# A change to a kernel

A Trainium2 kernel in raw Bass. Each change is traced through the code before it is run; then its result is given, and at the end why.

## The inputs

From the reference program:

~~~python
D_MODEL = 1024
BATCH = 1
SEQ = 256
DEPTH = 2
DEC_BATCH = 8
DEC_SEQ = 8
PAST_LEN = 2048
PAGE_SIZE = 128
MIX_WIDTH = D_MODEL
A_WIDTH = MIX_WIDTH // 2
B_WIDTH = MIX_WIDTH - A_WIDTH
CHUNK_A = 128
A_HEADS = 4
A_HEAD_DIM = A_WIDTH // A_HEADS
B_EXPAND = 128
B_HEADS = B_WIDTH // B_EXPAND
B_DK = B_EXPAND
B_DV = B_WIDTH // B_HEADS
B_QK = B_HEADS * B_DK
CHUNK_B = 64
IN_COLS = 2 * A_WIDTH + 2 * B_QK + 2 * B_WIDTH
SPLITS = [A_WIDTH, 2 * A_WIDTH, 2 * A_WIDTH + B_QK, 2 * A_WIDTH + 2 * B_QK, 2 * A_WIDTH + 2 * B_QK + B_WIDTH]
D_FF = 2816
N_EXPERTS = 8
TOP_K = 2
N_DENSE = (DEPTH + 1) // 2
N_MOE = DEPTH // 2
ALPHA = (2.0 * DEPTH) ** 0.25
BETA = (8.0 * DEPTH) ** -0.25
LN_EPS = 1e-5
RMS_EPS = 1e-6
kernel_name = "hymba_gmlp_hgrn2_deepnorm_adaln_moe_step"
_drawn_inputs = setup_inputs
def setup_inputs(seed: int = 0) -> dict:
    key = jax.random.key(seed)
    ks = jax.random.split(key, 32)
    def nrm(k, shape, scale):
        return jax.random.normal(k, shape, jnp.float32) * scale
    d = D_MODEL
    gate_offset = jnp.concatenate([jnp.zeros((2 * d,), jnp.float32), jnp.ones((d,), jnp.float32),
                                   jnp.zeros((2 * d,), jnp.float32), jnp.ones((d,), jnp.float32)])
    return {
        'x_prompt': nrm(ks[0], (BATCH, SEQ, d), 1.0),
        'x_sample': nrm(ks[1], (DEC_BATCH, DEC_SEQ, d), 1.0),
        'state_hgrn': nrm(ks[2], (DEPTH, DEC_BATCH, B_HEADS, B_DK, B_DV), 0.5),
        'c_prompt': nrm(ks[3], (BATCH, d), 1.0),
        'c_sample': nrm(ks[4], (DEC_BATCH, d), 1.0),
        'w_ada': nrm(ks[5], (DEPTH, d, 6 * d), 0.2 * d ** -0.5),
        'b_ada': nrm(ks[6], (DEPTH, 6 * d), 0.02) + gate_offset,
        'w_in': nrm(ks[7], (DEPTH, d, IN_COLS), d ** -0.5),
        'w_out': nrm(ks[8], (DEPTH, MIX_WIDTH, d), BETA * MIX_WIDTH ** -0.5),
        'a_ln_w': 1.0 + nrm(ks[9], (DEPTH, A_WIDTH), 0.02),
        'a_ln_b': nrm(ks[10], (DEPTH, A_WIDTH), 0.02),
        'a_ws': nrm(ks[11], (DEPTH, A_HEADS, CHUNK_A, CHUNK_A), CHUNK_A ** -0.5),
        'a_bs': 1.0 + nrm(ks[12], (DEPTH, A_HEADS, CHUNK_A), 0.02),
        'lb_logits': nrm(ks[13], (DEPTH, B_QK), 0.5),
        'b_norm_w': 1.0 + nrm(ks[14], (DEPTH, B_DV), 0.02),
        'ln1_w': 1.0 + nrm(ks[15], (DEPTH, d), 0.02),
        'ln1_b': nrm(ks[16], (DEPTH, d), 0.02),
        'ln2_w': 1.0 + nrm(ks[17], (DEPTH, d), 0.02),
        'ln2_b': nrm(ks[18], (DEPTH, d), 0.02),
        'w_ff_gate': nrm(ks[19], (N_DENSE, d, D_FF), d ** -0.5),
        'w_ff_up': nrm(ks[20], (N_DENSE, d, D_FF), d ** -0.5),
        'w_ff_down': nrm(ks[21], (N_DENSE, D_FF, d), BETA * D_FF ** -0.5),
        'w_router': nrm(ks[22], (N_MOE, d, N_EXPERTS), d ** -0.5),
        'e_gate': nrm(ks[23], (N_MOE, N_EXPERTS, d, D_FF), d ** -0.5),
        'e_up': nrm(ks[24], (N_MOE, N_EXPERTS, d, D_FF), d ** -0.5),
        'e_down': nrm(ks[25], (N_MOE, N_EXPERTS, D_FF, d), BETA * D_FF ** -0.5),
    }
def setup_inputs(seed=0):
    import zlib
    import numpy as np
    out = dict(_drawn_inputs(seed))
    spreads = {}
    factors = {'a_ln_w': 8.018, 'a_ln_b': 8.204, 'a_bs': 4.836, 'b_norm_w': 6.038}
    for name, (base, spread) in spreads.items():
        noise = np.random.default_rng([zlib.crc32(name.encode()), seed]).standard_normal(out[name].shape)
        drawn = base * np.exp(spread * noise) if base else spread * noise
        out[name] = __import__('jax').numpy.asarray(drawn.astype(out[name].dtype))
    for name, factor in factors.items():
        out[name] = (out[name] * factor).astype(out[name].dtype)
    return out
~~~

## The kernel

This version passes the check below. Parts that the changes do not touch are left out, as marked.

~~~python
from contextlib import ExitStack
import concourse.bass as bass
from concourse import mybir
ALU = mybir.AluOpType
ACT = mybir.ActivationFunctionType
AX = mybir.AxisListType
F32 = mybir.dt.float32
F32R = mybir.dt.float32r
I32 = mybir.dt.int32
P = 128
class Signal:
    def __init__(self, sem, per=1, base=0):
        self.sem, self.per, self.base = sem, per, base
    def at(self, turn, i=0):
        return turn * self.per + (self.base + i + 1)
def hybrid_trunk(nc, x_prompt, x_sample, state_hgrn, c_prompt, c_sample, w_ada, b_ada, w_in, w_out,
# ... lines 17 to 19 left out
    D = x_prompt.shape[2]
    TP = x_prompt.shape[1]
    NB, DS = x_sample.shape[0], x_sample.shape[1]
    TS = NB * DS
    T = TP + TS
    DEPTH = w_ada.shape[0]
    KD = D // P
    H = a_ws.shape[1]
    AW = H * P
    NE = w_router.shape[2]
# ... lines 30 to 32 left out
    NM = 6 * KD
    NC = 1 + NB
    TILES = [(0, P), (P, P), (TP, TS)]
    NT = len(TILES)
    VTILES = [(0, 0, P), (1, P, P), (2, TP, TS)]
# ... lines 38 to 40 left out
    CW = 256
# ... lines 42 to 47 left out
    WIN_ORDER = [6, 7, 4, 5, 8, 9, 2, 3, 0, 1, 10, 11]
    ADA_A = 2 * KD * P // CW
    NADA = 6 * D // CW
# ... lines 51 to 58 left out
    NEB = len(EB)
    parts = [w // CW for _, w in EB]
    MOE_ORDER = []
# ... lines 62 to 73 left out
    MOE_AT = {key: i for i, key in enumerate(MOE_ORDER)}
    NR = len(MOE_ORDER)
# ... lines 76 to 97 left out
    order = [("ada", i) for i in range(8)] + [("w", 0), ("w", 1), ("ada", 8)]
# ... lines 99 to 110 left out
    assert sorted(i for k, i in order if k == "ada") == list(range(NALL))
# ... lines 112 to 118 stand in the diff
            s = key[1] % 2 if key[0] == "w" else 2 + key[1] % 4
        else:
            if key == turned[0]:
# ... lines 122 to 130 left out
    with ExitStack() as ctx:
        def sb(name, shape, dt=F32, c=ctx):
            return c.enter_context(nc.sbuf_tensor(name, shape, dt))
        def signal(name, per=1, base=0):
            return Signal(ctx.enter_context(nc.semaphore(name)), per, base)
# ... lines 136 to 138 left out
        xT = sb("xT", [P, KD, T])
        ident = sb("ident", [P, P])
# ... lines 141 to 147 left out
        eps = sb("eps", [P, 3])
# ... lines 149 to 153 left out
        fold = sb("fold", [P, KD, NC])
        warm = sb("warm", [P, 1])
        modT = sb("modT", [P, NM, NC])
        wide = sb("wide", [P, 2 * CW])
# ... lines 158 to 163 stand in the diff
        act_hi = sb("act_hi", [P, KD, T], F32R, c=mixer)
# ... lines 165 to 167 left out
        with ExitStack() as c1:
# ... lines 169 to 176 left out
            S = sb("S", [P, H, T], c=c1)
# ... lines 178 to 198 left out
            ms, rs = vmv, vstat
# ... lines 200 to 205 stand in the diff
                lnx = sb("lnx", [P, 4, T], c=cx)
# ... lines 207 to 212 stand in the diff
            aa2 = sb("aa", [P, 2, 512], c=c2)
            sil, aa = (a[:].rearrange("p c n -> p (c n)")[:, 0:2 * T] for a in (sil2, aa2))
            lg = sb("lg", [P, 8, NT, NE], c=c2)
            cmp = sb("cmp", [P, 2, NT, NE, NE], c=c2)
            red = sb("red", [P, 8, NT], c=c2)
# ... lines 218 to 228 stand in the diff
                xg1 = [sb("xg1_hi", [P, KD, 2 * P], F32R, c=c4), sb("xg1_lo", [P, KD, 2 * P], F32R, c=c4)]
            dT_hi, dT_lo = ([a[:, 0:2 * T].rearrange("p (j t) -> p j t", t=T) for a in pair]
                            for pair in ((y_hi, tok_hi[:, 0, :]), (y_lo, tok_hi[:, 1, :])))
        with ExitStack() as c3:
            xtok = sb("xtok", [P, NT, D], c=c3)
            crow = sb("crow", [NC, D], c=c3)
            vrow = sb("vrow", [NV, DEPTH, P], c=c3)
# ... lines 236 to 246 stand in the diff
        crow_in = signal("crow_in")
# ... lines 248 to 331 left out
        x_ready = signal("x_ready", 2)
# ... lines 333 to 354 left out
        y_half = signal("y_half")
        NF = KD // 2
        gx_mm = signal("gx_mm", NE // 2 * NF)
        xg_hi_ready = signal("xg_hi_ready", NE // 2 * NF)
        xg_lo_ready = signal("xg_lo_ready", NE // 2 * NF)
        w_used = signal("w_used", NR)
        e_silu = signal("e_silu", NE * NEB)
        ea_ready = signal("ea_ready", NE * NEB)
# ... lines 363 to 375 stand in the diff
        out_T = signal("out_T", 2)
# ... lines 377 to 407 left out
        def expert_source(e, kind, b, i):
# ... lines 409 to 412 left out
            return tiled((e_gate if kind == "gate" else e_up)[0, e])[:, k0:k0 + nk, c0:c0 + w]
        def expert_slot(buf, s, kind, b):
            n = D if kind == "down" else EB[b][1]
# ... lines 416 to 421 stand in the diff
            return st[:].rearrange("p a b v -> p (a b v)") if s == RAW else kdsp[:]
        @block.sync
        def _(sp):
            def load(key, s, old):
# ... lines 426 to 429 left out
                what = ("ada",) + divmod(key[1], NADA) if key[0] == "ada" else split_keys[key[1]]
                sp.dma_start(slot_as(raw_slot(s), what[0]), chunk_source(*what)).then_inc(raw_in[s].sem, 16)
            sp.dma_start(crow[0:1, :], c_prompt).then_inc(crow_in.sem, 16)
            sp.dma_start(crow[1:NC, :], c_sample).then_inc(crow_in.sem, 16)
# ... lines 434 to 436 left out
            sp.dma_start(xtok[0:TS, 2, :], x_sample.rearrange("b s d -> (b s) d")).then_inc(x_in.sem, 16)
# ... lines 438 to 445 left out
            def expert_load(i, before_it):
                e, kind, b, part = MOE_ORDER[i]
# ... lines 448 to 462 left out
            for n, (half, t) in enumerate((half, t) for half in range(2) for t in range(NT)):
# ... lines 464 to 468 left out
                dst = y_prompt[0, t0:t0 + nt, cols] if t < 2 else y_sample.rearrange("b s d -> (b s) d")[:, cols]
                sp.dma_start(dst, xtok[0:nt, t, cols]).then_inc(outs.sem, 16)
            sp.wait_ge(outs.sem, 16 * 2 * NT)
        @block.gpsimd
        def _(pool):
            count = [0]
            def link(ins):
                count[0] += 1
                ins.then_inc(pool_link.sem, 1)
                pool.wait_ge(pool_link.sem, count[0])
            link(pool.memset(ident[:], 0.0))
            link(pool.affine_select(out=ident[:], in_=ident[:], compare_op=ALU.not_equal, fill=1.0, base=0,
                                    pattern=[[-1, P]], channel_multiplier=1))
# ... lines 482 to 485 left out
            for i, h in enumerate(LEVELS):
# ... lines 487 to 489 left out
                link(pool.affine_select(out=right, in_=one, compare_op=ALU.is_ge, fill=0.0, base=0,
                                        pattern=[[-2 * h, nb], [0, h]], channel_multiplier=1))
                link(pool.affine_select(out=right, in_=right, compare_op=ALU.is_ge, fill=0.0, base=h - 1,
                                        pattern=[[2 * h, nb], [0, h]], channel_multiplier=-1))
            link(pool.memset(keep[:], 1.0))
            link(pool.memset(keep[:, 0:TP].rearrange("p (a t) -> p a t", t=P)[:, :, 0:1], 0.0))
# ... lines 496 to 501 stand in the diff
                                    pattern=[[-DS, NB]], channel_multiplier=1))
            link(pool.affine_select(out=in_seq[:], in_=in_seq[:], compare_op=ALU.is_ge, fill=0.0, base=DS - 1,
                                    pattern=[[DS, NB]], channel_multiplier=-1))
            link(pool.tensor_tensor(in_half[:], in_seq[:, 0:NB // 2], in_seq[:, NB // 2:NB], ALU.add))
# ... lines 506 to 508 left out
            link(pool.affine_select(out=lower_e[:], in_=ones[:, 0:NE * NE].rearrange("p (i j) -> p i j", j=NE),
                                    compare_op=ALU.is_ge, fill=0.0, base=-1, pattern=[[1, NE], [-1, NE]],
                                    channel_multiplier=0))
            link(pool.memset(eps[:, 0:1], LN_EPS))
            link(pool.memset(eps[:, 2:3], 32.0 * 32.0 * LN_EPS))
            pool.memset(eps[:, 1:2], RMS_EPS).then_inc(consts.sem, 1)
            for l in range(DEPTH):
# ... lines 516 to 521 stand in the diff
                    pool.dma_start(states[h], state_hgrn[l, :, h].rearrange("b d v -> d b v")).then_inc(st_in[h].sem, 16)
# ... lines 523 to 527 left out
                pool.affine_select(out=wsT[:], in_=wsT[:], compare_op=ALU.is_ge, fill=0.0, base=0,
                                   pattern=[[0, H], [1, P]], channel_multiplier=-1).then_inc(ws_masked.sem, 1)
# ... lines 530 to 543 left out
                pool.dma_start(chunkv_sample[l].rearrange("b s a -> (b s) a"), vtok[0:TS, 2, :]).then_inc(cv_out.sem, 16)
# ... lines 545 to 549 left out
            pool.wait_ge(sp_out.sem, 16 * DEPTH)
            pool.wait_ge(cv_out.sem, 32 * DEPTH)
            for h in range(H):
                pool.wait_ge(st_out[h].sem, 16 * DEPTH)
            pool.affine_select(out=before[:], in_=ones[:], compare_op=ALU.is_ge, fill=0.0, base=-1,
                               pattern=[[1, P]], channel_multiplier=-1).then_inc(consts.sem, 1)
            pool.wait_ge(hs_ready.sem, hs_ready.at(DEPTH - 1, 7))
            pool.wait_ge(hp_ready.sem, hp_ready.at(DEPTH - 1, 7))
            for kk in range(KD):
                last = pool.tensor_scalar(xT[:, kk, :], xT[:, kk, :], lnA[:, DEPTH - 1, kk:kk + 1],
                                          lnA[:, DEPTH - 1, KD + kk:KD + kk + 1], ALU.mult, ALU.add)
# ... lines 561 to 566 stand in the diff
            pool.dma_start(ln_rows[:, 1, :], ln2_b[DEPTH - 1].partition_broadcast(P)).then_inc(fin_in.sem, 16)
# ... lines 568 to 578 left out
        def chunk_end(key):
            kind, l, c = key
# ... lines 581 to 595 left out
            return (6, 5 if ADA_A // 2 <= p < FREE_7 else 7)[p % 2]
# ... lines 597 to 604 stand in the diff
            n = VTILES[t][2]
# ... lines 606 to 608 left out
        def square_rows(i):
# ... lines 610 to 616 stand in the diff
            return (bank[1], bank[2]) if i else (bank[7], bank[6])
        @block.tensor
        def _(pe):
# ... lines 620 to 1041 left out
            def places():
                pe.wait_ge(sel_ready.sem, 1)
                pe.wait_ge(consts.sem, 3 + DEPTH)
# ... lines 1045 to 1059 left out
            def fill(rd, p, f):
                if p == 0:
# ... lines 1062 to 1068 stand in the diff
                else:
                    pe.wait_ge(xg_lo_ready.sem, xg_lo_ready.at(rd, NF * p + f - 1))
                b = bank[gather_bank(p, f)]
                for j in range(2):
                    kk = 2 * f + j
                    rows = [(tok_hi, 0), (tok_hi, 1), (tok_lo, 0), (tok_lo, 1), (tok_hi, 2)]
# ... lines 1075 to 1083 left out
            def gate_up(rd, e, kind, b, part):
# ... lines 1085 to 1091 left out
                if (kind, b) == ("gate", 0) and e % 2 == 0:
                    pe.wait_ge(xg_lo_ready.sem, xg_lo_ready.at(rd, NF * (e // 2) + NF // 2 * (part + 1) - 1))
# ... lines 1094 to 1100 left out
                last.then_inc(w_used.sem, 1)
            def turn(rd, e, b):
# ... lines 1103 to 1106 left out
                for j in range(EB[b][1] // P):
                    last = pe.transpose(bank[7][:, j * P:(j + 1) * P], aa2[:, b % 2, j * P:(j + 1) * P], ident[:])
                last.then_inc(eT_mm.sem, 1)
            def down(rd, e, b, part):
                wh, wl = slots(rd, e, "down", b, part)
# ... lines 1112 to 1118 stand in the diff
                        cols = slice(512 * half, 512 * half + 512)
                        last = split_mm(bank[5 + half][:, :], aT_hi[:, kt, :], aT_lo[:, kt, :], wh[:, j, cols], wl[:, j, cols],
                                        b == 0 and kt == 0, b == NEB - 1 and kt == EB[b][1] // P - 1, w_moves=True)
                last.then_inc(w_used.sem, 1)
            def last_down(rd):
# ... lines 1124 to 1126 left out
                for half in range(2):
                    cols = slice(512 * half, 512 * half + 512)
                    for j in range(2):
                        last = split_mm(bank[5 + half][:, :], aT_hi[:, j, :], aT_lo[:, j, :], wh[:, j, cols], wl[:, j, cols],
                                        False, j == 1, w_moves=True)
# ... lines 1132 to 1162 stand in the diff
                    more = e < NE - 2
# ... lines 1164 to 1174 left out
                    for b in range(1, NEB):
                        if b > 1:
                            turn(rd, e, b - 1)
# ... lines 1178 to 1213 stand in the diff
                experts(rd)
            def turn_out(m, t):
                _, t0, n = VTILES[t]
# ... lines 1217 to 1220 left out
            for m in range(KD):
                pe.wait_ge(x_added.sem, rounds * KD + (m // 4 * 4 + 4))
# ... lines 1223 to 1228 left out
        def _(act):
            links = [0]
            def link(ins):
                links[0] += 1
                ins.then_inc(act_link.sem, 1)
                act.wait_ge(act_link.sem, links[0])
# ... lines 1235 to 1324 left out
            for l in range(DEPTH):
# ... lines 1326 to 1331 left out
                for w in range(NWIN):
                    if w != 1:
                        make_hi(min(base + w + 2, base + NWIN - 1))
                    what, half = WIN_ORDER[w] // 2, WIN_ORDER[w] % 2
                    for i in [j for kk in range(KD) for j in group_ada.get((0, kk), [])] if (l, w) == (0, 0) else []:
                        ada_rows(i)
                    if w == 8:
                        act.wait_ge(tok_sum.sem, tok_sum.at(l, 3))
                        act.activation(vtok[0:TS, 2, :], vtok[0:TS, 2, :], ACT.Gelu).then_inc(v_sd.sem, 1)
# ... lines 1341 to 1343 left out
                    for m in range(NT if what in (1, 4) else 2):
# ... lines 1345 to 1347 left out
                        if what in (1, 4):
                            t0, n = TILES[m]
                            dst = (vtok if what == 1 else itok)[0:n, m, half * CW:(half + 1) * CW]
                            src, func = b[0:n, 0:CW], ACT.Gelu if what == 1 and m < 2 else ACT.Copy
                            if m == 2:
                                if w > 4:
                                    act.wait_ge(tok_sum.sem, tok_sum.at(l, w - 5))
                                act.activation(low_rows, b[TS:2 * TS, 0:CW], ACT.Copy)
                        else:
# ... lines 1357 to 1362 stand in the diff
                            ada_rows(i)
# ... lines 1364 to 1368 left out
                    if w == 2:
                        act.wait_ge(ws_T.sem, ws_T.at(l, 0))
                        act.activation(wsT[:].rearrange("p h t -> p (h t)"), bank[7][:, :], ACT.Copy).then_inc(ws_read.sem, 1)
                    if w == 1:
                        act.wait_ge(h_lo.sem, h_lo.at(l, 3))
                        act.activation(stack_r[:, :, 0:TS], act_hi[:, :, TP:T], ACT.Copy)
                        act.activation(stack_r[:, :, TS:2 * TS], act_lo[:, :, TP:T], ACT.Copy).then_inc(h_hi.sem, 1)
# ... lines 1376 to 1478 left out
            act.activation(spread[0:TS, 2, P - TS:P], ident[0:TS, 0:TS], ACT.Copy).then_inc(spread_ready.sem, 1)
            def gathered(rd, p, f):
                act.wait_ge(gx_mm.sem, gx_mm.at(rd, NF * p + f))
                act.activation(xg_hi[p % 2][:, 2 * f:2 * f + 2, :].rearrange("p k s -> p (k s)"),
                               bank[gather_bank(p, f)][:, :], ACT.Copy).then_inc(xg_hi_ready.sem, 1)
            def used(rd, e, kind, b, part):
# ... lines 1485 to 1487 left out
                act.wait_ge(w_used.sem, w_used.at(rd, i))
# ... lines 1489 to 1493 left out
            def turned(rd, e, b):
                n, w = NEB * e + b, EB[b][1]
                act.wait_ge(eT_mm.sem, eT_mm.at(rd, n))
                if n:
                    pe_, pb = divmod(n - 1, NEB)
# ... lines 1499 to 1514 stand in the diff
                for e in range(NE):
# ... lines 1516 to 1528 left out
                    for b in range(1, NEB):
# ... lines 1530 to 1538 left out
                        silu(rd, e, b)
# ... lines 1540 to 1549 stand in the diff
                        if b < NEB - 1:
# ... lines 1551 to 1559 left out
            rounds = act.value_load(rounds_i[0:1, 0:1], min_val=1, max_val=NT)
# ... lines 1561 to 1564 left out
            act.activation(fmv[:, :, 2], fmv[:, :, 1], ACT.Sqrt, bias=eps[:, 0:1]).then_inc(f_sd.sem, 1)
            act.wait_ge(f_rs.sem, 1)
            for n in POOL_OUT:
# ... lines 1568 to 1571 left out
                act.activation(xtok[0:nt, t, cols], xtok[0:nt, t, cols], ACT.Copy, scale=fmv[0:nt, t, 3:4]).then_inc(f_by_rs.sem, 1)
        @block.vector
        def _(dve):
            links = [0]
            def link(ins):
                links[0] += 1
                ins.then_inc(dve_link.sem, 1)
                dve.wait_ge(dve_link.sem, links[0])
# ... lines 1580 to 1593 left out
            def per_seq(m0, n=KD):
                return modT[:, m0:m0 + n, 1:NC].unsqueeze(3).to_broadcast([P, n, NB, DS])
            def samples(ap):
                return ap.rearrange("p k (b s) -> p k b s", s=DS)
# ... lines 1598 to 2016 left out
            dve.tensor_scalar(cnt[:, 9:10], cnt[:, 8:9], P + 0.5, 1.0, ALU.is_gt, ALU.add).then_inc(sc_read.sem, 1)
# ... lines 2018 to 2032 left out
            link(dve.tensor_tensor(lg[:, 1], lg[:, 1], over_e(2), ALU.mult))
            link(dve.tensor_tensor(lg[:, 4], lg[:, 1], sel, ALU.mult))
            link(dve.tensor_reduce(red[:, 3, :], lg[:, 4], AX.X, ALU.add))
# ... lines 2036 to 2042 stand in the diff
                dve.wait_ge(xg_hi_ready.sem, xg_hi_ready.at(rd, NF * p + f))
                ks = slice(2 * f, 2 * f + 2)
                dve.tensor_tensor(xg_lo[p % 2][:, ks, :].rearrange("p k s -> p (k s)"), bank[gather_bank(p, f)][:, :],
                                  xg_hi[p % 2][:, ks, :].rearrange("p k s -> p (k s)").bitcast(F32),
                                  ALU.subtract).then_inc(xg_lo_ready.sem, 1)
# ... lines 2048 to 2051 left out
            def gated(rd, e, b):
                n, w = NEB * e + b, EB[b][1]
                dve.wait_ge(w_used.sem, w_used.at(rd, MOE_AT[e, "up", b, parts[b] - 1]))
# ... lines 2055 to 2058 left out
            def turned(rd, e, b):
                w = EB[b][1]
                dve.wait_ge(ea_hi.sem, ea_hi.at(rd, NEB * e + b))
# ... lines 2062 to 2103 stand in the diff
                        expert_lo(rd, 1, 1)
                expert_lo(rd, 2, 2)
                for e in range(NE):
# ... lines 2107 to 2120 left out
                        weighted(rd, e - 1)
# ... lines 2122 to 2145 stand in the diff
                            dve.tensor_scalar(posm, posm, -float(P), None, ALU.add).then_inc(flushed.sem, 1)
                            dve.wait_ge(flushed.sem, flushed.at(rd, 0))
# ... lines 2148 to 2169 stand in the diff
                used(rd, NE - 1, "down", NEB - 2, 1)
                expert_lo(rd, NR, NR)
# ... lines 2172 to 2178 stand in the diff
            rounds = dve.value_load(rounds_i[0:1, 0:1], min_val=1, max_val=NT)
            with dve.Fori(0, rounds) as rd:
# ... lines 2181 to 2230 left out
~~~

## The check

Each version is built for the chip and then run in the instruction-level simulator with its race detector on. The run must end, and the outputs must be finite and agree with the reference within bounds. A version can fail by a data race, a semaphore race, a deadlock, NaN or inf, wrong values, a read of memory that it has not written, or a refusal by the build. The simulator fills memory that was never written with NaN and refuses most reads of bytes that still belong to an earlier tile.

## Change 1, to the kernel above

~~~diff
--- before.py
+++ after.py
@@ -112,7 +112,7 @@
     assert sorted(i for k, i in order if k == "w") == list(range(NSPLIT))
     turned = [("w", split_index["win", 1, c]) for c in WIN_ORDER[:2]] + [("ada", LATE_AT[1] + j) for j in range(LATE[1])]
     turned += [("w", split_index["win", 1, c]) for c in WIN_ORDER[2:4]]
-    TURNED = dict(zip(turned, (0, 1, 2, 3, 2, 3, 0, 2, 3, 1)))
+    TURNED = dict(zip(turned, (0, 1, 2, 3, 2, 3, 0, 2, 3, 0)))
     loads, landed, times, holds, ring = [], {}, [0] * (RAW + 2), [None] * (RAW + 2), 0
     for key in order:
         if key[1] < (NWIN if key[0] == "w" else NEARLY):
@@ -158,6 +158,7 @@
         nmean = wide[:, 0:T]
         low_rows = wide[0:TS, 0:CW]
         w_rt = sb("w_rt", [P, KD, NE])
+        row_of = sb("row_of", [P, NT + 1])
         V_ADA, V_LN1W, V_LN1B, V_LN2W, V_LN2B = 0, NM, NM + KD, NM + 2 * KD, NM + 3 * KD
         V_LB, V_BN = NM + 4 * KD, NM + 4 * KD + H
         mixer = ExitStack()
@@ -200,6 +201,8 @@
         with ExitStack() as c2:
             accT = sb("accT", [P, KD, T], c=c2)
             tok_hi = sb("tok_hi", [P, NT, D], F32R, c=c2)
+            with ExitStack() as cx:
+                zeros = sb("zeros", [P, D], c=cx)
             tok_lo = sb("tok_lo", [P, NT - 1, D], F32R, c=c2)
             with ExitStack() as cx:
                 squares4 = sb("squares4", [P, (NT * NE * P - 4 * T)], c=cx)
@@ -207,6 +210,8 @@
             with ExitStack() as cx:
                 ln_rows = sb("ln_rows", [P, 2, D], c=cx)
             G = sb("G", [P, NT, NE, P], F32R, c=c2)
+            with ExitStack() as cx:
+                y_two = sb("y_two", [P, 2, D], c=cx)
             y_hi = sb("y_hi", [P, D], F32R, c=c2)
             y_lo = sb("y_lo", [P, D], F32R, c=c2)
             sil2 = sb("sil", [P, 2, 512], c=c2)
@@ -218,11 +223,12 @@
             wslot = sb("wslot", [P, NE], c=c2)
             cnt = sb("cnt", [P, 16], c=c2)
             before = sb("before", [P, P], c=c2)
-            spread = sb("spread", [P, NT, P + 2 * NE], F32R, c=c2)
+            spread = sb("spread", [P, NT, P + 3 * NE], F32R, c=c2)
             lgT = sb("lgT", [NE, T], c=c2)
             fstat = sb("fstat", [P, NT, 2, 6], c=c2)
             fmv = sb("fmv", [P, NT, 4], c=c2)
             rounds_i = sb("rounds_i", [P, 1], I32, c=c2)
+            ids = sb("ids", [P, NE], I32, c=c2)
             with ExitStack() as c4:
                 hf = sb("hf", [P, KD, T], c=c4)
             with ExitStack() as c4:
@@ -236,11 +242,20 @@
             lt = sb("lt", [P, 8, H], c=c3)
         mixer.close()
         with ExitStack() as c5:
+            with ExitStack() as cx:
+                choice = sb("choice", [P, 4, D], c=cx)
             xg0 = [sb("xg0_hi", [P, KD, 2 * P], F32R, c=c5), sb("xg0_lo", [P, KD, 2 * P], F32R, c=c5)]
             aT_hi = sb("aT_hi", [P, 4, P], F32R, c=c5)
             aT_lo = sb("aT_lo", [P, 4, P], F32R, c=c5)
             GT = sb("GT", [P, T], F32R, c=c5)
         xg_hi, xg_lo = ([a[i] for a in (xg0, xg1)] for i in range(2))
+        y_rows = nc.dram_tensor("y_rows", [P + 2 * T, D], F32, kind="Internal").ap()
+        y_buf = [y_two[:, i, :] for i in range(2)]
+        back = [choice[:, 0:2, :], choice[:, 2:4, :],
+                accT[:].rearrange("p k t -> p (k t)")[:, 0:2 * D].rearrange("p (j d) -> p j d", d=D)]
+        gated_s = accT[:].rearrange("p k t -> p (k t)")[:, 2 * D:2 * D + KD * TS].rearrange("p (k s) -> p k s", s=TS)
+        Y_ZERO = 2 * T // P
+        Y_TURN = 16 * (NE - 1 + 4)
         banks = ctx.enter_context(nc.psum_tensor("bank", [P, 8, 512], F32))
         bank = [banks[:, i, :] for i in range(8)]
         rows_in = signal("rows_in")
@@ -363,13 +378,14 @@
         eT_mm = signal("eT_mm", NE * NEB)
         ea_hi = signal("ea_hi", NE * NEB)
         ea_lo = signal("ea_lo", NE * NEB)
-        yw_hi = signal("yw_hi", 2 * NE)
-        yw_lo = signal("yw_lo", 2 * NE)
+        yw_hi = signal("yw_hi", NE + 1)
+        yw_lo = signal("yw_lo", NE + 1)
         GT_mm = signal("GT_mm", NE)
-        GT_read = signal("GT_read", NE)
+        GT_read = signal("GT_read")
         wsl_ready = signal("wsl_ready", NE)
-        sc_mm = signal("sc_mm", NE * KD)
-        sc_read = signal("sc_read", NE * KD, base=1)
+        y_moved = signal("y_moved")
+        sc_mm = signal("sc_mm", 2 * KD)
+        sc_read = signal("sc_read", 2 * KD, base=1)
         flushed = signal("flushed", 3)
         x_added = signal("x_added", KD, base=KD)
         fin_in = signal("fin_in")
@@ -416,6 +432,8 @@
             return buf[:, s, :].rearrange("p (k n) -> p k n", n=n)
         def moe_raw(i):
             return (MOE_RAW0 + i) % RAW
+        def y_free(rd, e):
+            return y_moved.sem, rd * Y_TURN + 16 * (Y_ZERO + (max(e - 1, 0) if e < NE - 1 else e))
         def raw_slot(s):
             if s < RAW:
                 return raw[:, s, :]
@@ -496,6 +514,10 @@
             link(pool.memset(keep[:, TP:T].rearrange("p (a t) -> p a t", t=DS)[:, :, 0:1], 0.0))
             link(pool.iota(col_iota[:], pattern=[[1, P]], base=0, channel_multiplier=0,
                            allow_small_or_imprecise_dtypes=True))
+            link(pool.iota(row_of[:, 0:NT], pattern=[[P, NT]], base=P, channel_multiplier=1,
+                           allow_small_or_imprecise_dtypes=True))
+            link(pool.iota(row_of[:, NT:NT + 1], pattern=[[P, 1]], base=0, channel_multiplier=1,
+                           allow_small_or_imprecise_dtypes=True))
             link(pool.tensor_copy(rep8[:].rearrange("p (b s) -> p b s", s=DS),
                                   ident[0:DS, 0:DS].unsqueeze(1).to_broadcast([DS, NB, DS])))
             link(pool.affine_select(out=in_seq[:], in_=ones[0:TS, 0:NB], compare_op=ALU.is_ge, fill=0.0, base=0,
@@ -516,6 +538,10 @@
                 if l == 0:
                     pool.wait_ge(hs_ready.sem, 1)
                 else:
+                    pool.wait_ge(x_ready.sem, x_ready.at(0, 0))
+                    link(pool.memset(zeros[:], 0.0))
+                    for i in range(Y_ZERO):
+                        pool.dma_start(y_rows[P * (i + 1):P * (i + 2), :], zeros[:]).then_inc(y_moved.sem, 16)
                     pool.wait_ge(x_ready.sem, x_ready.at(l - 1, 1))
                 pool.dma_start(ws[:], a_ws[l].rearrange("h t s -> t h s")).then_inc(prep_in.sem, 16)
                 def state_in(h):
@@ -561,6 +587,19 @@
             last.then_inc(x_ready.sem, 1)
             pool.wait_ge(rounds_ready.sem, 1)
             rounds = pool.value_load(rounds_i[0:1, 0:1], min_val=1, max_val=NT)
+            pool.wait_ge(y_moved.sem, 16 * Y_ZERO)
+            with pool.Fori(0, rounds) as rd:
+                for e in range(NE - 1):
+                    pool.wait_ge(wsl_ready.sem, wsl_ready.at(rd, e))
+                    pool.wait_ge(yw_hi.sem, yw_hi.at(rd, e))
+                    pool.wait_ge(yw_lo.sem, yw_lo.at(rd, e))
+                    pool.indirect_dma_start(y_rows, bass.IndirectOffsetOnAxis(ids[:, e:e + 1], 0), y_buf[e % 2],
+                                            None).then_inc(y_moved.sem, 16)
+                pool.wait_ge(*y_free(rd, NE - 1))
+                for dst, rows in ((back[0], P), (back[2], P + T)):
+                    pool.dma_start(dst, y_rows[rows:rows + TP, :].rearrange("(j p) d -> p j d", p=P)).then_inc(y_moved.sem, 16)
+                for j in range(2):
+                    pool.dma_start(back[1][0:TS, j, :], y_rows[P + TP + T * j:P + TP + T * j + TS, :]).then_inc(y_moved.sem, 16)
             pool.wait_ge(GT_mm.sem, rounds * NE)
             link(pool.tensor_tensor(ln_rows[:, 0, 0:1], eps[:, 0:1], eps[:, 1:2], ALU.add))
             pool.dma_start(ln_rows[:, 0, :], ln2_w[DEPTH - 1].partition_broadcast(P)).then_inc(fin_in.sem, 16)
@@ -597,8 +636,8 @@
         ada_wide = wide[:, 2 * CW - P:2 * CW]
         one_of_four = ident[:].rearrange("p (m c) -> p m c", m=4)[:, :, 0:NC]
         MOD_BEFORE = {ADA_A // 2: (0, 0), NADA // 2: (0, 1), NEARLY // 2: (1, 0), LATE_AT[2] // 2: (1, 1)}
-        def scatter_bank(e, m):
-            return (5, 7, 3, 4, 6)[m % 5] if e == NE - 1 else 0
+        def scatter_bank(m):
+            return (5, 7, 3, 4, 6)[m % 5]
         def gather_bank(p, f):
             return (0, 7, 3, 4)[f] if p == 0 else 0
         def score_rows(i, t):
@@ -610,7 +649,7 @@
             return [squares4[:, j * T:(j + 1) * T] for j in range(4)] if i else [lnx[:, j, :] for j in range(2)]
         sel, comb, posm = lg[:, 3], lg[:, 5], lg[:, 6]
         TOP_K = 2
-        MW = P + 2 * NE
+        MW = P + 3 * NE
         NROWS = 7 * DEPTH + 1
         HI_AHEAD = 2
         def sum_banks(i):
@@ -1062,7 +1101,6 @@
                     if f % 2 == 0:
                         pe.wait_ge(h2_lo.sem, NT * (f // 2 + 1))
                 elif f % 2 == 0:
-                    pe.wait_ge(GT_read.sem, GT_read.at(rd, 2 * p - 2 + f // 2))
                     pe.wait_ge(wsl_ready.sem, wsl_ready.at(rd, 2 * p - 2 + f // 2))
                     if p == 1 and f == 0:
                         pe.wait_ge(G_ready.sem, G_ready.at(rd, 1))
@@ -1112,7 +1150,8 @@
                 if part == 0:
                     pe.wait_ge(ea_lo.sem, ea_lo.at(rd, NEB * e + b))
                     if b == 0 and e:
-                        pe.wait_ge(yw_lo.sem, yw_lo.at(rd, 2 * (e - 1) + 1))
+                        pe.wait_ge(yw_hi.sem, yw_hi.at(rd, e - 1))
+                        pe.wait_ge(yw_lo.sem, yw_lo.at(rd, e - 1))
                 for j in range(2):
                     kt = 2 * part + j
                     for half in range(2):
@@ -1132,31 +1171,45 @@
                     last.then_inc(*((w_used.sem, 1) if half else (y_half.sem, 1)))
             def token_map(rd, e):
                 if e:
-                    pe.wait_ge(sc_read.sem, sc_read.at(rd, KD * e - 1))
-                if e == 0:
+                    pe.wait_ge(wsl_ready.sem, wsl_ready.at(rd, e - 1))
+                    if e < NE - 1:
+                        pe.wait_ge(xg_lo_ready.sem, xg_lo_ready.at(rd, NF * ((e + 1) // 2) + 2 * ((e - 1) % 2) + 1))
+                else:
                     pe.wait_ge(spread_ready.sem, 2)
                 for t, t0, n in VTILES:
-                    last = pe.matmul(bank[0][:, MW * t + P - n:MW * (t + 1)], G[0:n, t, e, :], spread[0:n, t, P - n:MW],
-                                     start=True, stop=True)
+                    if e == NE - 1:
+                        last = pe.matmul(bank[0][:, MW * t + P - n:MW * (t + 1)], G[0:n, t, e, :], spread[0:n, t, P - n:MW],
+                                         start=True, stop=True)
+                    else:
+                        last = pe.matmul(bank[0][:, 0:MW - P], G[0:n, t, e, :], spread[0:n, t, P:MW],
+                                         start=(t == 0), stop=(t == NT - 1))
                 last.then_inc(GT_mm.sem, 1)
-            def scatter(rd, e, m):
-                b = bank[scatter_bank(e, m)]
+            def turn_sums(rd, m):
+                if m:
+                    pe.wait_ge(sc_read.sem, sc_read.at(rd, m - 1))
+                else:
+                    pe.wait_ge(GT_read.sem, GT_read.at(rd))
+                    pe.wait_ge(wsl_ready.sem, wsl_ready.at(rd, NE - 1))
+                    pe.wait_ge(flushed.sem, flushed.at(rd, 1))
+                for t, t0, n in VTILES:
+                    z = back[t // 2][0:n, t % 2, m * P:(m + 1) * P]
+                    last = pe.transpose(bank[0][:, t0:t0 + n], z, ident[0:n, 0:n])
+                last.then_inc(sc_mm.sem, 1)
+            def scatter(rd, m):
+                b = bank[scatter_bank(m)]
                 if m == 0:
-                    pe.wait_ge(GT_read.sem, GT_read.at(rd, e))
-                    pe.wait_ge(wsl_ready.sem, wsl_ready.at(rd, e))
-                    if e < NE - 2:
-                        pe.wait_ge(xg_lo_ready.sem, xg_lo_ready.at(rd, NF * (e // 2 + 1) + 2 * (e % 2) + 1))
-                elif e < NE - 1 or m >= 5:
-                    pe.wait_ge(sc_read.sem, sc_read.at(rd, KD * e + m - (1 if e < NE - 1 else 5)))
-                if m == 1 and e == NE - 1:
+                    pe.wait_ge(GT_read.sem, GT_read.at(rd))
+                elif m >= 5:
+                    pe.wait_ge(sc_read.sem, sc_read.at(rd, KD + m - 5))
+                if m == 1:
                     pe.wait_ge(ea_ready.sem, ea_ready.at(rd, NE * NEB - 1))
                 if m % 4 == 0:
-                    pe.wait_ge(yw_lo.sem, yw_lo.at(rd, 2 * e + m // 4))
+                    pe.wait_ge(yw_lo.sem, yw_lo.at(rd, NE - 1 + m // 4))
                 pe.matmul(b[:, 0:T], y_hi[:, m * P:(m + 1) * P], GT[:], start=True, stop=False)
                 pe.matmul(b[:, 0:T], y_lo[:, m * P:(m + 1) * P], GT[:], start=False, stop=True).then_inc(sc_mm.sem, 1)
             def experts(rd):
                 pe.wait_ge(G_ready.sem, G_ready.at(rd, 0))
-                pe.wait_ge(sc_read.sem, rd * (NE * KD) + 1)
+                pe.wait_ge(sc_read.sem, rd * (2 * KD) + 1)
                 for f in range(NF):
                     fill(rd, 0, f)
                 for e in range(NE):
@@ -1178,36 +1231,33 @@
                         gate_up(rd, e, "gate", b, 0)
                         if b == 1:
                             turn(rd, e, 0)
-                        if b == 2 and e:
-                            scatter(rd, e - 1, 5)
+                        back_here = e == NE - 1 and b in (3, 4)
                         if b in (3, 4) and more:
                             fill(rd, e // 2 + 1, 2 * (e % 2) + b - 3)
+                        if back_here:
+                            turn_sums(rd, 4 * (b - 3))
                         if parts[b] == 2:
                             gate_up(rd, e, "gate", b, 1)
-                        if b < 3 and e:
-                            scatter(rd, e - 1, 6 * (b - 1))
+                        if back_here:
+                            turn_sums(rd, 4 * (b - 3) + 1)
                         gate_up(rd, e, "up", b, 0)
-                        if b < 3 and e:
-                            scatter(rd, e - 1, 6 * (b - 1) + 1)
+                        if back_here:
+                            turn_sums(rd, 4 * (b - 3) + 2)
                         if parts[b] == 2:
                             gate_up(rd, e, "up", b, 1)
-                        if b == 1 and e:
-                            scatter(rd, e - 1, 2)
+                        if back_here:
+                            turn_sums(rd, 4 * (b - 3) + 3)
                         if b == 2:
                             token_map(rd, e)
                         if b < NEB - 1:
                             down(rd, e, b - 1, 0)
-                            if b == 1 and e:
-                                scatter(rd, e - 1, 3)
                             down(rd, e, b - 1, 1)
-                            if b == 1 and e:
-                                scatter(rd, e - 1, 4)
                 down(rd, NE - 1, NEB - 2, 0)
                 turn(rd, NE - 1, NEB - 1)
                 down(rd, NE - 1, NEB - 2, 1)
                 last_down(rd)
                 for m in range(KD):
-                    scatter(rd, NE - 1, m)
+                    scatter(rd, m)
             pe.wait_ge(rounds_ready.sem, 1)
             rounds = pe.value_load(rounds_i[0:1, 0:1], min_val=1, max_val=NT)
             with pe.Fori(0, rounds) as rd:
@@ -1357,6 +1407,8 @@
                             t = 2 * half + m
                             dst = {0: ug[:, t, :], 2: q[:, t, :], 3: fe[:, t, :], 5: ug[:, H + t, :]}[what]
                             src = b[:, 0:T]
+                            if (l, what, t) == (1, 2, 0):
+                                act.wait_ge(y_moved.sem, 16 * Y_ZERO)
                             func = {0: ACT.Gelu, 2: ACT.Silu, 3: ACT.Sigmoid, 5: ACT.Silu}[what]
                         act.activation(dst, src, func).then_inc(proj_read.sem, 1)
                         for i in group_ada.get((w, m), []) if l == 0 and w > 1 else []:
@@ -1499,16 +1551,17 @@
                     act.wait_ge(w_used.sem, w_used.at(rd, MOE_AT[pe_, "down", pb, min(parts[pb], w // (2 * P)) - 1]))
                 act.activation(aT_hi[:].rearrange("p j s -> p (j s)")[:, 0:w], bank[7][:, 0:w], ACT.Copy).then_inc(ea_hi.sem, 1)
             def weighted(rd, e):
-                if e:
-                    act.wait_ge(sc_mm.sem, sc_mm.at(rd, KD * e - 1))
                 act.wait_ge(wsl_ready.sem, wsl_ready.at(rd, e))
+                act.wait_ge(*y_free(rd, e))
+                if e < NE - 1:
+                    act.activation(y_buf[e % 2][:, 0:512], bank[5][:, :], ACT.Copy, scale=wslot[:, e:e + 1]).then_inc(yw_hi.sem, 1)
+                    return
                 for half in range(2):
-                    if e == NE - 1:
-                        act.wait_ge(*((w_used.sem, w_used.at(rd, MOE_AT[e, "down", NEB - 1, 0])) if half else (y_half.sem, y_half.at(rd))))
+                    act.wait_ge(*((w_used.sem, w_used.at(rd, MOE_AT[e, "down", NEB - 1, 0])) if half else (y_half.sem, y_half.at(rd))))
                     act.activation(y_hi[:, 512 * half:512 * half + 512], bank[5 + half][:, :], ACT.Copy,
                                    scale=wslot[:, e:e + 1]).then_inc(yw_hi.sem, 1)
             def experts(rd):
-                act.wait_ge(sc_read.sem, rd * (NE * KD) + 1)
+                act.wait_ge(sc_read.sem, rd * (2 * KD) + 1)
                 for f in range(NF):
                     gathered(rd, 0, f)
                 expert_hi(rd, HI_AHEAD, SPL - 1)
@@ -1540,10 +1593,8 @@
                         used(rd, e, "up", b, 0)
                         if parts[b] == 2:
                             used(rd, e, "up", b, 1)
-                        if b == 2:
+                        if b == 2 and e == NE - 1:
                             act.wait_ge(GT_mm.sem, GT_mm.at(rd, e))
-                            if e:
-                                act.wait_ge(sc_mm.sem, sc_mm.at(rd, KD * e - 1))
                             act.activation(GT[:, 0:TP].rearrange("p (t n) -> p t n", n=P),
                                            bank[0][:, 0:2 * MW].rearrange("p (t n) -> p t n", n=MW)[:, :, 0:P], ACT.Copy)
                             act.activation(GT[:, TP:T], bank[0][:, 2 * MW + P - TS:2 * MW + P], ACT.Copy).then_inc(GT_read.sem, 1)
@@ -2036,7 +2087,9 @@
             link(dve.reciprocal(red[:, 4, :], red[:, 3, :]))
             link(dve.tensor_tensor(comb, lg[:, 4], over_e(4), ALU.mult))
             link(dve.tensor_copy(spread[:, :, P:P + NE], comb))
-            dve.tensor_tensor(spread[:, :, P + NE:MW], comb, spread[:, :, P:P + NE].bitcast(F32),
+            dve.scalar_tensor_tensor(spread[:, :, P + 2 * NE:MW], lg[:, 2], float(T), row_of[:, 0:NT].unsqueeze(2)
+                                     .to_broadcast([P, NT, NE]), ALU.mult, ALU.add)
+            dve.tensor_tensor(spread[:, :, P + NE:P + 2 * NE], comb, spread[:, :, P:P + NE].bitcast(F32),
                               ALU.subtract).then_inc(spread_ready.sem, 1)
             expert_lo(0, 0, 0)
             def gathered(rd, p, f):
@@ -2062,42 +2115,47 @@
                 dve.tensor_tensor(aT_lo[:].rearrange("p j s -> p (j s)")[:, 0:w], bank[7][:, 0:w],
                                   aT_hi[:].rearrange("p j s -> p (j s)")[:, 0:w].bitcast(F32), ALU.subtract).then_inc(ea_lo.sem, 1)
             def weighted(rd, e):
+                dve.wait_ge(*y_free(rd, e))
+                if e < NE - 1:
+                    dve.tensor_scalar(y_buf[e % 2][:, 512:D], bank[6][:, :], wslot[:, e:e + 1], None, ALU.mult).then_inc(yw_lo.sem, 1)
+                    return
                 for half in range(2):
                     cols = slice(512 * half, 512 * half + 512)
-                    dve.wait_ge(yw_hi.sem, yw_hi.at(rd, 2 * e + half))
+                    dve.wait_ge(yw_hi.sem, yw_hi.at(rd, e + half))
                     dve.scalar_tensor_tensor(y_lo[:, cols], bank[5 + half][:, :], wslot[:, e:e + 1], y_hi[:, cols].bitcast(F32),
                                              ALU.mult, ALU.subtract).then_inc(yw_lo.sem, 1)
-            def scattered(rd, e, m):
-                dve.wait_ge(sc_mm.sem, sc_mm.at(rd, KD * e + m))
-                b = bank[scatter_bank(e, m)]
-                if e == NE - 1:
-                    gt = 5 * KD + m
-                    dve.scalar_tensor_tensor(xT[:, m, 0:TP], b[:, 0:TP], modT[:, gt, 0:1], xT[:, m, 0:TP], ALU.mult, ALU.add)
-                    dve.tensor_tensor(accT[:, m, TP:T].rearrange("p (b s) -> p b s", s=DS), b[:, TP:T].rearrange("p (b s) -> p b s", s=DS),
-                                      modT[:, gt, 1:NC].unsqueeze(2).to_broadcast([P, NB, DS]), ALU.mult).then_inc(sc_read.sem, 1)
-                    if m % 4 == 3:
-                        ks = slice(m - 3, m + 1)
-                        dve.wait_ge(sc_read.sem, sc_read.at(rd, KD * e + m))
-                        dve.tensor_tensor(xT[:, ks, TP:T], xT[:, ks, TP:T], accT[:, ks, TP:T], ALU.add).then_inc(x_added.sem, 4)
-                elif e:
-                    dve.wait_ge(sc_read.sem, sc_read.at(rd, KD * (e - 1) + m))
-                    dve.tensor_tensor(accT[:, m, :], accT[:, m, :], b[:, 0:T], ALU.add).then_inc(sc_read.sem, 1)
-                else:
-                    dve.tensor_copy(accT[:, m, :], b[:, 0:T]).then_inc(sc_read.sem, 1)
-            def flush_prompt(rd, ms):
-                dve.wait_ge(x_ready.sem, x_ready.at(DEPTH - 1, 0))
-                dve.wait_ge(sc_read.sem, sc_read.at(rd, KD * (NE - 2) + KD - 1))
-                for m in ms:
-                    dve.scalar_tensor_tensor(xT[:, m, 0:TP], accT[:, m, 0:TP], modT[:, 5 * KD + m, 0:1], xT[:, m, 0:TP],
-                                             ALU.mult, ALU.add)
-            def flush_samples(rd):
-                dve.tensor_tensor(samples(accT[:, :, TP:T]), samples(accT[:, :, TP:T]), per_seq(5 * KD),
-                                  ALU.mult).then_inc(flushed.sem, 1)
-                dve.wait_ge(flushed.sem, flushed.at(rd, 1))
-                dve.tensor_tensor(xT[:, :, TP:T], xT[:, :, TP:T], accT[:, :, TP:T], ALU.add).then_inc(flushed.sem, 1)
-                dve.wait_ge(flushed.sem, flushed.at(rd, 2))
+            def slot_rows(rd, e):
+                dve.wait_ge(GT_mm.sem, GT_mm.at(rd, e))
+                dve.tensor_reduce(wslot[:, e:e + 1], bank[0][:, 0:2 * NE].rearrange("p (g e) -> p g e", e=NE)[:, :, e], AX.X, ALU.add)
+                dve.tensor_tensor(ids[:, e:e + 1], bank[0][:, 2 * NE + e:2 * NE + e + 1], row_of[:, NT:NT + 1],
+                                  ALU.max).then_inc(wsl_ready.sem, 1)
+            def sum_choices(rd):
+                dve.wait_ge(y_moved.sem, rd * Y_TURN + (16 * Y_ZERO + Y_TURN))
+                dve.tensor_tensor(back[0], back[0], back[2], ALU.add)
+                dve.tensor_tensor(back[1][0:TS, 0, :], back[1][0:TS, 0, :], back[1][0:TS, 1, :], ALU.add).then_inc(flushed.sem, 1)
+            def gated_add(b, m):
+                gt = 5 * KD + m
+                dve.scalar_tensor_tensor(xT[:, m, 0:TP], b[:, 0:TP], modT[:, gt, 0:1], xT[:, m, 0:TP], ALU.mult, ALU.add)
+                dve.tensor_tensor(gated_s[:, m, :].rearrange("p (b s) -> p b s", s=DS), b[:, TP:T].rearrange("p (b s) -> p b s", s=DS),
+                                  modT[:, gt, 1:NC].unsqueeze(2).to_broadcast([P, NB, DS]), ALU.mult).then_inc(sc_read.sem, 1)
+            def sums_added(rd, m):
+                dve.wait_ge(sc_mm.sem, sc_mm.at(rd, m))
+                if m == 0:
+                    dve.wait_ge(x_ready.sem, x_ready.at(DEPTH - 1, 0))
+                gated_add(bank[0], m)
+                if m == KD - 1:
+                    dve.wait_ge(sc_read.sem, sc_read.at(rd, m))
+                    dve.tensor_tensor(xT[:, :, TP:T], xT[:, :, TP:T], gated_s, ALU.add).then_inc(flushed.sem, 1)
+                    dve.wait_ge(flushed.sem, flushed.at(rd, 2))
+            def scattered(rd, m):
+                dve.wait_ge(sc_mm.sem, sc_mm.at(rd, KD + m))
+                gated_add(bank[scatter_bank(m)], m)
+                if m % 4 == 3:
+                    ks = slice(m - 3, m + 1)
+                    dve.wait_ge(sc_read.sem, sc_read.at(rd, KD + m))
+                    dve.tensor_tensor(xT[:, ks, TP:T], xT[:, ks, TP:T], gated_s[:, ks, :], ALU.add).then_inc(x_added.sem, 4)
             def experts(rd):
-                dve.wait_ge(sc_read.sem, rd * (NE * KD) + 1)
+                dve.wait_ge(sc_read.sem, rd * (2 * KD) + 1)
                 for f in range(NF):
                     gathered(rd, 0, f)
                     if f == NF - 2:
@@ -2122,24 +2180,23 @@
                     for b in range(1, NEB):
                         if b > 1:
                             turned(rd, e, b - 1)
-                        if b == 2 and e:
-                            scattered(rd, e - 1, 5)
+                        back_here = e == NE - 1 and b in (3, 4)
                         used(rd, e, "gate", b, 0)
                         if b == 1:
                             turned(rd, e, 0)
                         if b in (3, 4) and more:
                             gathered(rd, e // 2 + 1, 2 * (e % 2) + b - 3)
-                        if b < 3 and e:
-                            scattered(rd, e - 1, 6 * (b - 1))
+                        if back_here:
+                            sums_added(rd, 4 * (b - 3))
                         if parts[b] == 2:
                             used(rd, e, "gate", b, 1)
-                        if b < 3 and e:
-                            scattered(rd, e - 1, 6 * (b - 1) + 1)
+                        if back_here:
+                            sums_added(rd, 4 * (b - 3) + 1)
                         if parts[b] == 1:
                             gated(rd, e, b)
                         used(rd, e, "up", b, 0)
-                        if e == NE - 1 and b in (3, 4):
-                            flush_prompt(rd, range(4 * (b - 3), 4 * (b - 2)))
+                        if back_here:
+                            sums_added(rd, 4 * (b - 3) + 2)
                         if e == 0 and b in (1, 2):
                             mark_slots(b + 1)
                         if e == 4 and b == 1:
@@ -2148,22 +2205,19 @@
                             mark_slots(0)
                         if parts[b] == 2:
                             gated(rd, e, b)
-                            if b == 1 and e:
-                                scattered(rd, e - 1, 2)
                             used(rd, e, "up", b, 1)
-                        if b == 2:
-                            dve.wait_ge(GT_read.sem, GT_read.at(rd, e))
-                            dve.tensor_reduce(wslot[:, e:e + 1], bank[0][:, 0:NT * MW].rearrange("p (t n) -> p t n", n=MW)[:, :, P:MW]
+                        if back_here:
+                            sums_added(rd, 4 * (b - 3) + 3)
+                        if b == 2 and e < NE - 1:
+                            slot_rows(rd, e)
+                        if b == 2 and e == NE - 1:
+                            dve.wait_ge(GT_read.sem, GT_read.at(rd))
+                            dve.tensor_reduce(wslot[:, e:e + 1], bank[0][:, 0:NT * MW].rearrange("p (t n) -> p t n", n=MW)[:, :, P:P + 2 * NE]
                                               .rearrange("p t (g e) -> p t g e", e=NE)[:, :, :, e], AX.XY,
                                               ALU.add).then_inc(wsl_ready.sem, 1)
-                        if e == NE - 1 and b == 4:
-                            flush_samples(rd)
+                            sum_choices(rd)
                         if b < NEB - 1:
-                            if b == 1 and e:
-                                scattered(rd, e - 1, 3)
                             used(rd, e, "down", b - 1, 0)
-                            if b == 1 and e:
-                                scattered(rd, e - 1, 4)
                             used(rd, e, "down", b - 1, 1)
                 used(rd, NE - 1, "down", NEB - 2, 0)
                 turned(rd, NE - 1, NEB - 1)
@@ -2172,7 +2226,7 @@
                 used(rd, NE - 1, "down", NEB - 1, 0)
                 weighted(rd, NE - 1)
                 for m in range(KD):
-                    scattered(rd, NE - 1, m)
+                    scattered(rd, m)
                 dve.wait_ge(x_added.sem, x_added.at(rd, KD - 1))
             dve.memset(fmv[:], 1.0).then_inc(x_added.sem, KD)
             dve.wait_ge(rounds_ready.sem, 1)
~~~

### Trace

1. The diff in order.
- `TURNED`: last entry changes from 1 to 0.
- New SBUF: `row_of`, `zeros`, `y_two`, `ids`, `choice`; `spread` becomes P+3*NE wide. New DRAM `y_rows`, 128+640=768 rows.
- Signals: `yw_hi`/`yw_lo` 9 a round, `GT_read` 1, `sc_mm`/`sc_read` 16, new `y_moved`.
- Pool: two iotas, five zeroing DMAs, then seven scatters and four loads a round.
- PE: `token_map` gives 24 columns for e<7; `turn_sums` on bank 0; `scatter` only for e=7.
- ACT: a wait before `q[:, 0, :]` in layer 1; `weighted` writes `y_buf`; `GT` only at e=7.
- DVE: id column in `spread`, `slot_rows`, `sum_choices`, `gated_add`, `sums_added`, `scattered`.

2. Overlays. `y_two` is 2*1024*4 = 8192 bytes, the same as `y_hi` plus `y_lo`. `choice` is 16384 bytes, the same as `xg0_hi` plus `xg0_lo`. Is xg0 still in use when `back[0]` lands? Pair 2 (experts 4, 5) is its last user. The loads follow `y_free(rd, 7)`, which needs scatter 6 and hence the sixth expert's down products. Closed. `back[2]` takes accT columns 0..2047 and `gated_s` 2048..2559; accT has 8*320=2560. Net named growth is about 150 bytes.

3. `zeros` lies where a layer tensor lies. ACT holds its layer-1 write of `q[:, 0, :]` on `y_moved` 80 = 16*5, all five DMAs, so that count cannot be met early. The consumers of the slots that `TURNED` places are in lines left out; nothing printed contradicts the change.

4. Ids. `row_of[p,t]` = 128+128t+p, plus 320 where `lg[:, 2]` is 1; the largest row is 767. An empty slot gives 0, and `ALU.max` with p makes it p, so unused slots go to rows 0..127. One tensor input is PSUM, the other SBUF, and GpSimd touches no PSUM. The three-matmul sum starts at t=0, ends at t=2, and covers 24 columns. How `lg[:, 2]` is set is left out.

5. Bank 0. At e=1 `token_map` waits `wsl_ready` of 0 and xg_lo index 4+1; at e=6, index 12+3, the last fill of pair 3. e=7 waits `wsl_ready` of 6. `turn_sums(0)` waits `GT_read`, `wsl_ready` of 7 and `flushed` index 1; later ones wait the previous `sc_read`. Reads and writes alternate properly.

6. Does DVE `weighted(rd, e)` read `wslot` too soon, without a wait on `wsl_ready`? After `slot_rows(e)` the DVE signals `ea_lo` from later operations, PE's downs wait on that, and DVE waits `used(..., "down", ...)` before continuing. For e=6, with no fill, this chain still holds. Closed on the printed lines, save those omitted just before `weighted`.

7. Counts. `yw_hi` indices are 0..6, then 7 and 8. `sc_read` starts at 1, and index 15 gives 16rd+17, which is the next round's start. `Y_TURN` = 16*11 = 176; `sum_choices` waits 176rd+256, which is every DMA of the round. The last `weighted` waits 16*(5+7), again all seven scatters. No cycle appears: weighted(6) precedes scatter 6, then the loads, then `sum_choices`, then `turn_sums`.

8. Between rounds: are `y_rows` cleared? No printed line in `Fori` does so, so a second round would add the first round's rows again. This matters only if some expert gets more than 128 tokens. The mean is 640/8=80, so one round is likely but not shown.

9. Scatters against each other. Pool runs:
`pool.wait_ge(wsl_ready...)`, `pool.wait_ge(yw_hi...)`, `pool.wait_ge(yw_lo...)`, then `indirect_dma_start(y_rows, ...)`.
At e=0 the DMA is issued after 80 of `y_moved`. At e=1 it needs `yw_hi` and `yw_lo` of 1. Their writers wait `y_free(rd, 1)` = 16*(5+max(0,0)) = 80, which does not include scatter 0. Nothing else waits for scatter 0. So scatters 0 and 1 can be in flight together. Do they touch the same bytes? An expert with about 80 tokens leaves about 48 slots, and slot p of each goes to row p. Both scatters write, for instance, row 120 with their own data (zero by weight, but written). Token rows are disjoint, the spare rows are not.

10. Could the shared Pool queue order these? "DMA: Bandwidth & Descriptors" says that DMAs on one engine and queue are not ordered in their writes, and that only the full completion count is an order. Scatter 1 issues with no such wait. The same holds for e=2: its buffers wait for 96, which targets scatter 0, not scatter 1. The final load waits for all of them, so only spare rows are affected in value, yet the overlapping writes stay unordered.

11. The count itself. For e=2 the wait is 96 while scatter 1 may be in flight beside scatter 0. Both raise `y_moved`. The Trainium skill's DMA page warns that two in-flight DMAs sharing one semaphore can fill the count with increments of the later one. So `y_buf[0]` may be rewritten while scatter 0 still reads it. For e=3 the same happens with 112 and scatters 1 and 2. This is a second fault, a semaphore race, met one expert later.

12. Weighing. Capacity, ids, bank 0 and deadlock close. The stale rows of round two are conditional. The unordered writes of scatters 0 and 1 to rows 0..127 come first and hold in logic on every schedule; the ambiguous `y_moved` count follows at e=2. If the detector treats one queue as ordered, both would go unseen and the version would pass. The forecast is a data race on `y_rows`, with the semaphore race as its close rival.

Verdict before the run: it fails with a data race (chance of passing: 40 in 100).

### Result

The version failed with a data race.

~~~text
RaceCondition: Single-core race (core 0)
WRITE(y_rows) without proper synchronization with prior op WRITE(y_rows) that updates y_moved to 96, but this WRITE only waited on y_moved >= 80. Both are SDMA packets (numbered per (queue, engine) ring, over the whole run, in the order their producers registered them): prior is packet #35 on SWDGE queue 0 (qPoolDynamic) engine 9; current is packet #36 on SWDGE queue 0 (qPoolDynamic) engine 9: same ring (engine 9), but no packet from #35 up to (not including) #36 carries DMB or WB, and a bit on the later packet itself orders nothing before it. Remedy: DMB or WB on the earlier packet (or one be [cut]
Prior Instruction I-1583 :  PL DMACopy out=[dt.float32@y_rows_set:[[1024, 768], [1, 1024]]] in=[dt.float32@y_two_set:[[2048, 128], [1, 1024]], dt.int32@ids_set:[[8, 128], [1, 1]], R[Pool_last_index_1581]] queue=qPoolDynamic mode=Copy oob_is_err=True cce_op=AluOpType.bypass single_packet=False ant_dge_precooked=False  update:S[y_moved]+=16
Current Instruction I-1593 :  PL DMACopy out=[dt.float32@y_rows_set:[[1024, 768], [1, 1024]]] in=[dt.float32@y_two_set+1024:[[2048, 128], [1, 1024]], dt.int32@ids_set+1:[[8, 128], [1, 1]], R[Pool_last_index_1591]] queue=qPoolDynamic mode=Copy oob_is_err=True cce_op=AluOpType.bypass single_packet=False ant_dge_precooked=False  update:S[y_moved]+=16
~~~

## Trying a fix

Step 9 found it: packets #35 and #36 belong to scatters 0 (`ids`) and 1 (`ids+1`). The prior write raises `y_moved` to 96; the current one waited for 80. Pool must wait for `16 * (Y_ZERO + e)` before scatter `e`, which also cures step 11's shared count.

~~~diff
--- before.py
+++ after.py
@@ -594,4 +594,5 @@
                     pool.wait_ge(yw_hi.sem, yw_hi.at(rd, e))
                     pool.wait_ge(yw_lo.sem, yw_lo.at(rd, e))
+                    pool.wait_ge(y_moved.sem, rd * Y_TURN + 16 * (Y_ZERO + e))
                     pool.indirect_dma_start(y_rows, bass.IndirectOffsetOnAxis(ids[:, e:e + 1], 0), y_buf[e % 2],
                                             None).then_inc(y_moved.sem, 16)
~~~

Each scatter now starts after the previous one has landed, so rows 0..127 are written in order and 96, 112 and later counts each name finished scatters. The new wait needs only earlier DMAs, hence no cycle and no space. `Y_TURN` still counts eleven DMAs. Risks remain in what the stop hid: the overlay of `choice`, and stale rows in a second round, which is unlikely. Passing is the likelier outcome. Chance of passing: 80 in 100.

The patched version passed the check.

The pass confirms that the added wait removes the reported race and brings in no fault that the check finds; the patched version was not run on a chip. It is a cure: each scatter starts only after the one before has landed. It gives up the overlap of successive scatters. Making `y_free` count `e` scatters for every `e` should also order them, but would delay the writes to `y_buf`; no run tested that.

## Why change 1 failed

The rule that decides the case is that sharing a ring does not order two writes. It comes from the message and, in general terms, from the Trainium skill's "DMA: Bandwidth & Descriptors". Before the change no DMA carried these sums: PE multiplied them into PSUM and DVE added them into `accT`, paced by `sc_mm` and `sc_read`.

For the named writes the code points to no chip harm: token rows should be disjoint, though `lg[:, 2]` is set in left-out lines, and the loads never read the spare rows, as they begin at row `P`. The missing wait does allow harm elsewhere: the shared count can let `y_buf[0]` be rewritten while scatter 0 still reads it. That was not run.

The trace in hindsight. The forecast before the run was right. Steps 9 and 10 decided it.
Step 9's "Nothing else waits for scatter 0" holds only up to the issue of scatter 1: later, the writers at e=2 wait `y_free(rd, 2)` = 96, and Pool and DVE wait for all scatters.
The result settles step 12's doubt whether the detector orders two writes of one ring: it does not. Step 11's ambiguous count was not reported; the patched version lacks it, since each scatter now waits for all earlier ones. Step 8's uncleared `y_rows` in a second round stays in the patched version; the failed run stopped in the first round, as its counts 80 and 96 show, and whether the patched run reached a second is not shown.
Steps 3 (slot users), 4 and 9 (`lg[:, 2]`), 6 (lines before `weighted`) and 8 (a mean of 80, balance guessed) rested on left-out lines or a guess.

To carry over. When two DMAs can write the same bytes, check that the later one is issued only once the earlier one is known complete, for example by a wait, direct or through other engines, for its full completion count; a buffer-free wait two turns behind is aimed only at buffer reuse, and spare slots sent to common rows make the writes overlap.
